# A change to a kernel

A Trainium2 kernel in Tile. Each change is traced through the code before it is run; then its result is given, and at the end why.

## The inputs

From the reference program:

~~~python
D_MODEL = 1024
BATCH = 1
SEQ = 256
DEPTH = 1
MLA_HEADS = 8
MLA_NOPE = 64
MLA_ROPE = 32
MLA_QK = MLA_NOPE + MLA_ROPE
MLA_V = 64
MLA_W = MLA_HEADS * MLA_V
MLA_Q_RANK = 256
MLA_KV_RANK = 128
ROPE_THETA = 10000.0
Q_BLOCK = 128
RWKV_HEADS = 8
RWKV_N = 64
RWKV_W = RWKV_HEADS * RWKV_N
DECAY_LORA = 64
AAA_LORA = 64
GATE_LORA = 128
MIX_W = MLA_W + RWKV_W
MLA_IN = MLA_Q_RANK + MLA_KV_RANK + MLA_ROPE
RWKV_IN = 3 * RWKV_W + DECAY_LORA + AAA_LORA + GATE_LORA
IN_W = MLA_IN + RWKV_IN
N_GROUPS = 4
EXPERTS_PER_GROUP = 8
N_EXPERTS = N_GROUPS * EXPERTS_PER_GROUP
TOP_K = 2
D_EXPERT = 256
NORM_EPS = 1e-6
LNX_EPS = 64e-5
DEPTH_2 = 2
D_PLE = 256
D_POOL = 512
D_CONV = D_MODEL - D_POOL
POOL_WINDOWS = (2, 4, 8, 16)
N_POOL_GROUPS = len(POOL_WINDOWS)
POOL_GROUP_DIM = D_POOL // N_POOL_GROUPS
CONV_WIDTH = 31
D_IN_PROJ = D_POOL + 2 * D_CONV
D_FF_DENSE = 2816
N_EXPERTS_2 = 8
D_FF_EXPERT = 3584
N_DENSE = (DEPTH_2 + 1) // 2
N_MOE = DEPTH_2 // 2
LN_EPS = 1e-5
def setup_inputs(seed=0):
    out = dict(first_inputs(seed))
    for name, value in second_inputs(seed + 1).items():
        if name != "x":
            out[name + "_2"] = value
    return out
def setup_inputs(seed=0):
    import zlib
    import numpy as np
    out = dict(_drawn_inputs(seed))
    spreads = {}
    factors = {'g_cq': 39.512,
     'rw_k_k': 44.671,
     'rw_k_a': 3.895,
     'rw_lnx_g': 7.944,
     'rw_lnx_b': 34.814,
     'b_group': 39.959,
     'b_expert': 22.173,
     'pool_scale_2': 5.848,
     'conv_b_2': 6.229,
     'conv_ln_g_2': 21.887,
     'conv_ln_b_2': 24.998,
     'g_kn': 16.512,
     'g_ckv': 3.293,
     'g_qn': 3.153,
     'g_mla_out': 6.902,
     'g_ffn': 4.526}
    for name, (base, spread) in spreads.items():
        noise = np.random.default_rng([zlib.crc32(name.encode()), seed]).standard_normal(out[name].shape)
        drawn = base * np.exp(spread * noise) if base else spread * noise
        out[name] = __import__('jax').numpy.asarray(drawn.astype(out[name].dtype))
    for name, factor in factors.items():
        out[name] = (out[name] * factor).astype(out[name].dtype)
    return out
~~~

## The kernel

This version passes the check below. Parts that the changes do not touch are left out, as marked.

~~~python
import math
from contextlib import ExitStack
import concourse.bass as bass
import concourse.tile as tile
from concourse import mybir
from concourse.masks import make_identity
F32 = mybir.dt.float32
F32R = mybir.dt.float32r
I32 = mybir.dt.int32
U32 = mybir.dt.uint32
AF = mybir.ActivationFunctionType
ALU = mybir.AluOpType
AX = mybir.AxisListType
PSUM = bass.MemoryType.PSUM
ADD, SUB, MUL = ALU.add, ALU.subtract, ALU.mult
MAX, MIN, EQ = ALU.max, ALU.min, ALU.is_equal
P = 128
D = 1024
KC = D // P
NT = 2
TOK = 256
# ... lines 22 to 27 left out
class Kern:
# ... lines 29 to 35 left out
    def psum(self, ctx, bufs=8, name="ps"):
        return ctx.enter_context(self.tc.tile_pool(name=name, bufs=bufs, space=PSUM))
    def ps(self, pool=None):
        return (pool or self.ps_pool).tile([P, 512], F32, tag="ps", name=self.nm("ps"))
    def t(self, pool, shape, dt=F32, tag=None, bufs=None):
        n = self.nm(tag or "t")
        if tag is None:
            tag = n
        kw = {} if bufs is None else {"bufs": bufs}
        return pool.tile(list(shape), dt, tag=tag, name=n, **kw)
# ... lines 46 to 49 left out
        self.one = self.c([P, 1])
        nc.vector.memset(self.one, 1.0)
        self.ident = self.c([P, P])
        make_identity(nc, self.ident)
        self.ones_r, self.upper_r = self.c([P, P], F32R), self.c([P, P], F32R)
# ... lines 55 to 58 left out
    def stream_pools(self, ctx, raw=6, split=3, side="left"):
        tc = self.tc
        self.raw = ctx.enter_context(tc.tile_pool(name="raw", bufs=raw, reuse_waits="tile", side=side))
        self.spl = ctx.enter_context(tc.tile_pool(name="spl", bufs=split, reuse_waits="tile", side=side))
    def load(self, src, kc, n, room=None, queue=None, parts=1):
        r = self.t(self.raw, [P, kc, n], F32, tag="raw") if room is None else room.rearrange("p (k n) -> p k n", k=kc)
        for i in range(parts):
            o = (slice(None), slice(i * kc // parts, (i + 1) * kc // parts))
            self.loaded = (queue or self.nc.sync).dma_start(r[o], src.rearrange("(k p) n -> p k n", p=P)[o]).ins
        return r
    def split(self, src, shape=None, hi=None, lo=None, parts=1, engine=None):
        nc = self.nc
        if hi is None:
            shape = shape or list(src.shape)
            hi = self.t(self.spl, shape, F32R, tag="whi")
            lo = self.t(self.spl, shape, F32R, tag="wlo")
        parts = min(parts, src.shape[1]) if len(src.shape) > 2 else 1
        n = src.shape[1] // parts
        for i in range(parts):
            o = (slice(None), slice(i * n, (i + 1) * n))
            self.last = [nc.scalar.activation(hi[o], src[o], AF.Copy).ins,
                         (engine or nc.vector).tensor_tensor(lo[o], src[o], hi[o], op=SUB).ins]
        return hi, lo
    def behind(self, after):
        ctx = ExitStack()
        for i in after or ():
            ctx.enter_context(self.tc.issue_after(i))
        return ctx
    def mm3(self, out, a, b, first, last):
        mm = self.nc.tensor.matmul
        mm(out, a[0], b[0], start=first, stop=False)
        mm(out, a[0], b[1], start=False, stop=False)
        return mm(out, a[1], b[0], start=False, stop=last).ins
    def warm(self, func, after=None):
        src = self.one if after is None else after
        o = self.c([P, 1])
        self.nc.scalar.activation(o, src, func, scale=0.0, bias=self.one)
    def columns(self, pool, items, tmp):
        nc = self.nc
        out, group, rows = {}, [], 0
# ... lines 99 to 107 left out
        for group, rows in groups:
# ... lines 109 to 125 left out
    def transpose_rows(self, rows, hi, lo, col=None, bias=None, full=None):
# ... lines 127 to 139 left out
def mixer1(K, a, x, late, beside):
    nc, tc = K.nc, K.tc
    with ExitStack() as ctx:
        def open_pool(name, bufs=1, side="left"):
# ... lines 144 to 152 left out
        K.ps_pool = K.psum(ctxA)
        T = lambda shape, dt=F32: K.t(pool, shape, dt)
        L = lambda shape, dt=F32: K.t(poolL, shape, dt)
        A = lambda shape, dt=F32: K.t(poolA, shape, dt)
        W = lambda shape, tag, dt=F32, bufs=None: K.t(tmp, shape, dt, tag=tag, bufs=bufs)
        WB = lambda shape, tag, dt=F32, bufs=None: K.t(tmpB, shape, dt, tag=tag, bufs=bufs)
        WC = lambda shape, tag, dt=F32, bufs=None: K.t(tmpC, shape, dt, tag=tag, bufs=bufs)
        WA = lambda shape, tag, dt=F32, bufs=None: K.t(tmpA, shape, dt, tag=tag, bufs=bufs)
# ... lines 161 to 165 left out
        early = [w_in(1952)]
# ... lines 167 to 175 left out
        hT = (A([P, KC, TOK], F32R), A([P, KC, TOK], F32R))
        K.transpose_rows(xr, hT[0], hT[1], col=cols["g_mix"])
# ... lines 178 to 259 left out
        halves = [K.split(early[1 + h]) for h in range(2)]
# ... lines 261 to 272 left out
        sg = A([P, NT, 512])
# ... lines 274 to 378 left out
        K.ps_pool = K.psum(ctx, 4, "ps1")
# ... lines 380 to 401 left out
        for cc in (C1, C2, C3):
# ... lines 403 to 423 left out
        K.roots = []
# ... lines 425 to 691 left out
        ahead = [w_o(0, h, nc.gpsimd) for h in range(2)]
# ... lines 693 to 701 left out
    def finish():
        for nh in range(2):
            ps = [K.ps() for _ in range(NT)]
            for h in range(2):
                w = ahead[h] if nh == 0 else w_o(nh, h)
                for t in range(NT):
                    for c in range(4):
                        cc = 4 * h + c
                        K.mm3(ps[t], tuple(z[:, cc, t * P:(t + 1) * P] for z in cat),
                              tuple(z[:, c, :] for z in w), cc == 0, cc == KC - 1)
            for t in range(NT):
                o = x[:, t, nh * 512:(nh + 1) * 512]
                nc.vector.tensor_tensor(o, ps[t], o, op=ADD)
    return finish
def iota_row(K, pool, n, base=0, dt=F32):
    nc = K.nc
    it = K.t(pool, [P, n], I32, tag=f"ioti{n}", bufs=1)
    nc.gpsimd.iota(it, pattern=[[1, n]], base=base, channel_multiplier=0)
# ... lines 720 to 725 left out
    W = lambda shape, tag, dt=F32: K.t(pool, shape, dt, tag=tag, bufs=2)
# ... lines 727 to 732 left out
def top2_weights(K, pool, m8, f8, iota, comb, scale=None):
    nc = K.nc
    n = comb.shape[-1]
    W = lambda shape, tag, dt=F32: K.t(pool, shape, dt, tag=tag, bufs=2)
    d, w1, w2, c1 = W([P, 1], "d"), W([P, 1], "w1"), W([P, 1], "w2"), W([P, n], "c1")
# ... lines 738 to 746 left out
    nc.vector.tensor_tensor(comb, comb, c1, op=ADD)
def moe1_small(K, a, pool):
    nc = K.nc
    T = lambda shape: K.t(pool, shape)
    E = 32
# ... lines 752 to 760 left out
def moe1(K, a, x, wpool, small, beside=None, cap=32):
    nc, tc = K.nc, K.tc
    E, F = 32, 256
    with ExitStack() as ctx:
        def open_pool(name, bufs=1):
            return ctx.enter_context(tc.tile_pool(name=name, bufs=bufs, reuse_waits="tile", side="right"))
        pool, tmp, more = open_pool("e1"), open_pool("e1t", 2), open_pool("e1w", 2)
        T = lambda shape, dt=F32: K.t(pool, shape, dt)
        W = lambda shape, tag, dt=F32, bufs=None: K.t(tmp, shape, dt, tag=tag, bufs=bufs)
        wr, br, gp = small
        iota = iota_row(K, pool, 32)
        slots = iota
# ... lines 773 to 797 left out
        ps = K.ps()
        for k in range(KC):
            nc.tensor.matmul(ps[:36, :TOK], wr[:, k, :], tT[:, k, :], start=(k == 0), stop=(k == KC - 1))
        lT = W([P, TOK], "sg", bufs=1)[:36, :]
        nc.vector.tensor_copy(lT, ps[:36, :TOK])
        lg = K.ps()
# ... lines 804 to 810 left out
        A, comb, slot, over = T([P, NT, E], F32R), T([P, NT, E]), T([P, NT, E]), T([P, NT, E])
# ... lines 812 to 835 left out
        ps = K.ps()
# ... lines 837 to 840 left out
        def hots(e0):
            h = W([P, NT, 8, 32], "hot", F32R)
            for t in range(NT):
                eq = nc.vector.tensor_tensor(h[:, t], slots.unsqueeze(1).to_broadcast([P, 8, 32]),
                                             slot[:, t, e0:e0 + 8].unsqueeze(2).to_broadcast([P, 8, 32]), op=EQ).ins
            return h.rearrange("p t e s -> p t (e s)"), eq
# ... lines 847 to 857 left out
        ps = K.ps()
        for t in range(NT):
            nc.tensor.matmul(ps[:, :E], K.ones_r, A[:, t, :], start=(t == 0), stop=(t == 1))
        most, mosti = T([P, 1]), T([P, 1], I32)
# ... lines 862 to 904 left out
        acc = [K.ps() for _ in range(4)]
        xg, gu = None, []
        for g in range(8):
# ... lines 908 to 969 left out
            for h in range(2):
                dh = (W([P, 512], "dhi", F32R, 1), W([P, 512], "dlo", F32R, 1))
# ... lines 972 to 983 left out
        for t in range(NT):
            for h in range(2):
                o = x[:, t, h * 512:(h + 1) * 512]
                nc.vector.tensor_tensor(o, acc[2 * t + h], o, op=ADD)
AHEAD = (0, 2, 2, 2, 2, 2, 3, 0)
ALPHA = 4.0 ** 0.25
PARTS = 4
CV = 1
NV = 3
# ... lines 993 to 999 stand in the diff
    def room(self, pool, xg_bufs):
        self.pool, self.xg_bufs = pool, xg_bufs
        self.pw = self.T([P, NT, D])
    def phase(self, name, f, *args):
        with self.K.tc.tile_pool(name=name, bufs=2, reuse_waits="tile") as self.tmp:
            f(*args)
    def T(self, shape, dt=F32):
        return self.K.t(self.pool, shape, dt)
    def W(self, shape, tag, dt=F32, bufs=None):
        return self.K.t(self.tmp, shape, dt, tag=tag, bufs=bufs)
    def pair(self, shape=(P, KC, TOK)):
        return tuple(self.K.t(self.pool, list(shape), F32R, tag=tag) for tag in ("xTh", "xTl"))
    def params(self, pool, brief, tmp):
        K, a = self.K, self.a
# ... lines 1014 to 1022 left out
        K, nc = self.K, self.K.nc
# ... lines 1024 to 1042 left out
        K, nc = self.K, self.K.nc
        self.rc = self.W([P, 4, TOK], "rc", bufs=1)
        cnt = iota_row(K, self.tmp, 16, base=1)
# ... lines 1046 to 1051 left out
    def rows_T(self, hl, tiles=range(NT)):
        K, nc = self.K, self.K.nc
        for t in tiles:
            for q in range(2):
                ps = K.ps()
                for c in range(4):
                    cc = 4 * q + c
                    nc.tensor.transpose(ps[:, c * P:(c + 1) * P], self.x[:, t, cc * P:(cc + 1) * P], K.ident)
                o = lambda z: z[:, 4 * q:4 * q + 4, t * P:(t + 1) * P]
                K.split(ps.rearrange("p (c t) -> p c t", c=4), hi=o(hl[0]), lo=o(hl[1]))
    def feat(self, hl, wh, m, ps):
        K = self.K
# ... lines 1064 to 1072 left out
    def rows_out(self, hl, src, acc, halves=(0, 1), ahead={}, hook=None, at=0, cols=(0, 1)):
        K = self.K
        after, ws = None, {}
        for q in halves:
            for n, (t, h) in enumerate(((0, 0), (0, 1), (1, 0), (1, 1)) if q or at else ((0, 0), (1, 0), (0, 1), (1, 1))):
                if h not in cols:
                    continue
                if (q, h) not in ws:
                    with K.behind(after):
                        ws[q, h] = ahead[q, h] if (q, h) in ahead else self.quarter(src, q, h)
                parts = len(acc[t]) - 1 if h else 1
                for p in range(parts):
                    i = slice(p * 512 // parts, (p + 1) * 512 // parts)
                    for c in range(4):
                        cc = 4 * q + c
                        K.mm3(acc[t][h + p][:, :512 // parts], tuple(z[:, cc % z.shape[1], t * P:(t + 1) * P] for z in hl),
                              tuple(z[:, c, i] for z in ws[q, h]), cc == 0, cc == KC - 1)
# ... lines 1090 to 1098 stand in the diff
        for t in range(NT):
            yield t
            st = self.W([P, 2, 6], "bst")
            for h in range(2):
                o = x[:, t, h * 512:(h + 1) * 512]
                if acc is not None:
                    nc.vector.scalar_tensor_tensor(o, o, ALPHA, acc[t][h], op0=MUL, op1=ADD)
                nc.vector.bn_stats(st[:, h, :], o)
            mv = self.W([P, 2], "mv")
            nc.vector.bn_aggr(mv, st.rearrange("p a b -> p (a b)"))
            rs = K.rstd(self.tmp, mv[:, 1:2], 1, 1e-5)
            for h in range(2):
                i = slice(h * 512, (h + 1) * 512)
                nc.vector.scalar_tensor_tensor(x[:, t, i], x[:, t, i], mv[:, 0:1], gb[0][:, i], op0=SUB, op1=MUL)
                K.applied = [nc.vector.scalar_tensor_tensor(x[:, t, i], x[:, t, i], rs, gb[1][:, i], op0=MUL, op1=ADD).ins]
        yield NT
    def mixer(self, l):
        K, nc, a, x = self.K, self.K.nc, self.a, self.x
# ... lines 1117 to 1125 left out
        xT = self.pair()
# ... lines 1127 to 1129 left out
        first = K.last
# ... lines 1131 to 1133 left out
        pw = self.W([P, 4 * TOK], "cbtl", bufs=1)[:, :2 * TOK].rearrange("p (a d) -> p a d", a=4)
        nc.sync.dma_start(pw, a["pool_w_2"][l].rearrange("g c d -> c g d"))
        ds = []
# ... lines 1137 to 1205 left out
        ps = K.ps()
# ... lines 1207 to 1212 left out
        acc = [[K.ps() for _ in range(2)] for _ in range(NT)]
        half = lambda h: self.rows_out(cat, a["w_out_2"][l], acc, (0,), {(0, h): self.quarter(a["w_out_2"][l], 0, h)}, cols=(h,))
        half(0)
        ps = K.ps()
# ... lines 1217 to 1228 left out
        pT = self.ple_rows(l)
        w = [K.split(K.load(a["conv_pw_2"][l], 4, 512), parts=PARTS)]
        cat = [self.W([P, 4 * TOK], tag, F32R, 1).rearrange("p (c t) -> p c t", c=4) for tag in ("cbth", "cbtl")]
        for m in range(4):
            ps = K.ps()
            self.feat(sp, w, m, ps[:, :TOK])
            K.split(ps[:, :TOK], hi=cat[0][:, m, :], lo=cat[1][:, m, :])
# ... lines 1236 to 1242 stand in the diff
        self.xT = self.pair()
        for t in range(NT):
            self.rows_T(self.xT, (t,))
            self.after = K.last
    def ple_part(self, l):
        K = self.K
        w = K.load(self.a["ple_w_2"][l], 2, D)
# ... lines 1250 to 1252 left out
        hi = [self.W([P, 32, 32], "dg", F32R, 2).rearrange("p q c -> p (q c)") for _ in range(2)]
        lo = [self.W([P, 4 * (TOK + 28)], "v4", F32R, V4B)[:, :D] for _ in range(2)]
        for c in range(2):
            K.split(w[:, c, :], hi=hi[c], lo=lo[c])
        self.ple_w = (hi, lo)
    def ple_rows(self, l):
        K, nc, a = self.K, self.K.nc, self.a
        pr = [self.W([P, 256], "pd", bufs=4) for _ in range(NT)]
        for t in range(NT):
            nc.scalar.dma_start(pr[t], a["p_2"][l, 0, t * P:(t + 1) * P, :])
        pT = self.W([P, 4, TOK], "rc", F32R, 1)
        pT = (pT[:, 0:2, :], pT[:, 2:4, :])
        for t in range(NT):
# ... lines 1266 to 1286 stand in the diff
        if l:
            xT = self.xT
            ahead = {(0, h): K.split(K.load(gate[0:512, h * 512:(h + 1) * 512], 4, 512), parts=PARTS, engine=nc.gpsimd) for h in range(2)}
            acc = [[K.ps() for _ in range(2 + t)] for t in range(NT)]
            self.rows_out(xT, gate, acc, ahead=ahead, hook=lambda: self.rows_T(xT, (1,)), at=1)
        else:
            xT = self.pair()
            acc = [[K.ps() for _ in range(2)] for _ in range(NT)]
            self.rows_T(xT, (0,))
            self.rows_out(xT, gate, acc, hook=lambda: self.rows_T(xT, (1,)))
        for t, c0, n in ((0, 0, 512), (0, 512, 512), (1, 0, 512)) + (((1, 512, 256), (1, 768, 256)) if l else ((1, 512, 512),)):
# ... lines 1298 to 1304 left out
    def dense(self):
        K, nc, a = self.K, self.K.nc, self.a
        xT, after = self.xT, self.after
        acc = [[K.ps() for _ in range(2)] for _ in range(NT)]
        nf = 2816 // P
        todo = None
        for f in range(nf + 1):
            u, m = divmod(f, 2)
            if f < nf:
# ... lines 1314 to 1320 left out
                sg, hd = self.W([P, TOK], "fsg"), self.W([P, TOK], "fhd")
# ... lines 1322 to 1326 left out
            if todo is not None:
                f_, hh_ = todo
                if f_ % 2 == 0:
                    with K.behind(after if f_ == 0 else None):
                        w2 = K.split(K.load(a["dense_w2_2"][0, f_ * P:f_ * P + 256, :], 2, D))
                for t in range(NT):
                    for h in range(2):
                        K.mm3(acc[t][h], tuple(z[:, t * P:(t + 1) * P] for z in hh_),
                              tuple(z[:, f_ % 2, h * 512:(h + 1) * 512] for z in w2), f_ == 0, f_ == nf - 1)
            todo = (f, hh)
        for _ in self.norm(acc, "ln2_g_2", "ln2_b_2", 0):
# ... lines 1338 to 1349 stand in the diff
            n = 0
            for z in self.wr:
                for r in xT:
                    for k in range(KC):
                        nc.tensor.matmul(ps[:E, t * P:(t + 1) * P], z[:, k, :], r[:, k, t * P:(t + 1) * P],
                                         start=(n == 0), stop=(n == 4 * KC - 1))
                        n += 1
        xs = self.pair((P, NT, D))
# ... lines 1358 to 1372 stand in the diff
        tops = [top2(K, self.tmp, lt[:, t, :], iota, A[:, t, :]) for t in range(NT)]
        with K.behind([tops[1][2]]):
# ... lines 1375 to 1392 stand in the diff
                for i in range(2):
# ... lines 1394 to 1474 stand in the diff
                for i in range(2):
# ... lines 1476 to 1490 stand in the diff
                sg = b0[:, 1536:]
                w = b1[:, :1024]
                hd, hT = b1[:, 1024:1536], b1[:, 1536:]
                sl, cb, ci = self.W([P, NT, E], "fsl", bufs=1), self.W([P, NT, E], "fcb", bufs=1), self.W([P, E], "fci", F32, 1)
                def rows(src, q):
                    nc.gpsimd.dma_start(w.rearrange("p (k n) -> p k n", k=2), src[q * 256:(q + 1) * 256, :].rearrange("(k p) n -> p k n", p=P))
                def half(src):
                    for q in range(4):
                        rows(src, q)
                        for c in range(2):
                            nc.tensor.matmul(ps, g[:, 2 * q + c, :], w[:, c * 512:(c + 1) * 512], start=(q + c == 0), stop=(q + c == 4))
                for r0 in range(cap, TOK, P):
# ... lines 1503 to 1505 left out
                    with tc.For_i(0, E, 1) as e:
# ... lines 1507 to 1509 left out
                        with tc.If(ne_ > r0):
# ... lines 1511 to 1518 left out
                                        n_ += 1
                                nc.vector.tensor_copy(g[:, k, :], ps[:, :P])
                            for t in range(NT):
# ... lines 1522 to 1528 stand in the diff
                                half(pick("exp_w3_2")[:, i])
                                nc.vector.tensor_tensor(hd, sg, ps, op=MUL)
                                for c in range(4):
                                    nc.tensor.transpose(ps[:, c * P:(c + 1) * P], hd[:, c * P:(c + 1) * P], K.ident)
                                nc.vector.tensor_copy(hT, ps)
                                for h in range(2):
                                    for q in range(2):
                                        rows(pick("exp_w2_2")[i, h * 512:(h + 1) * 512], q)
                                        for c in range(2):
                                            cc = 2 * q + c
# ... lines 1539 to 1541 left out
                                    for t in range(NT):
                                        nc.tensor.matmul(ps, hotT[:, t, :], sg, start=True, stop=True)
# ... lines 1544 to 1546 left out
                            s2 = self.W(shp, "fsh", bufs=2)
                            nc.vector.tensor_copy(s2, z)
                            nc.vector.tensor_copy(z[:, :, 0:E - 1], s2[:, :, 1:E])
# ... lines 1550 to 1609 stand in the diff
        K = Kern(nc, tc, ctx)
        x = K.c([P, NT, D])
        for t in range(NT):
            nc.sync.dma_start(x[:, t, :], a["x"][0, t * P:(t + 1) * P, :])
        K.base_consts()
        B = Block2(K, a, x)
        b2c = ctx.enter_context(tc.tile_pool(name="b2c", bufs=1))
        c0 = ctx.enter_context(ExitStack())
        m1c = c0.enter_context(tc.tile_pool(name="m1c", bufs=1))
        with ExitStack() as late:
            small = []
            def beside(tmp):
# ... lines 1622 to 1624 left out
            c1 = ctx.enter_context(ExitStack())
            K.ps_pool, K.ps_f = K.psum(c1, 6), K.psum(c1, 2, "psf")
            wpool = c1.enter_context(tc.tile_pool(name="wp", bufs=5, reuse_waits="tile"))
            K.t(wpool, [P, 2, D], F32, tag="dn0", bufs=2)
            w_out()
        moe1(K, a, x, wpool, small, B.fill_taps)
        c1.close()
        c0.close()
# ... lines 1633 to 1647 stand in the diff
        'pool_w_2', 'pool_scale_2', 'conv_w_2', 'conv_b_2', 'conv_ln_g_2', 'conv_ln_b_2', 'conv_pw_2', 'w_out_2',
        'ln1_g_2', 'ln1_b_2', 'dense_w1_2', 'dense_w3_2', 'dense_w2_2', 'router_w_2', 'exp_w1_2', 'exp_w3_2',
        'exp_w2_2', 'ln2_g_2', 'ln2_b_2', 'ple_gate_w_2', 'ple_w_2']
_OUT = ((1, 256, 1024), 'float32')
def kernel(**inputs):
# ... lines 1653 to 1657 left out
    for name in _INS:
        a = _np.ascontiguousarray(inputs[name])
        arrays[f"in_{name}_dram"] = a
        args[name] = nc.dram_tensor(f"in_{name}_dram", a.shape, mybir.dt.from_np(a.dtype), kind="ExternalInput").ap()
# ... lines 1662 to 1667 left out
~~~

## The check

Each version is built for the chip and then run in the instruction-level simulator with its race detector on. The run must end, and the outputs must be finite and agree with the reference within bounds. A version can fail by a data race, a semaphore race, a deadlock, NaN or inf, wrong values, a read of memory that it has not written, or a refusal by the build. The simulator fills memory that was never written with NaN and refuses most reads of bytes that still belong to an earlier tile. Tile gives a tile its slot at its first write; tiles of one tag take their slots in the order in which the code first writes them, while other ready work may be reordered; a deadlock over slots is found when the kernel is built. The race detector takes semaphore waits and drains, with what follows from them, as order. Queue order serves between TensorE's matmuls and transposes, except in the row-tile case below; on another engine it does not order a compute instruction's write after an earlier compute instruction's read, whatever the distance. It also counts as data races, when nothing orders them, two engines on one PSUM bank and 32-partition quadrant, reads included; two matmuls from different row tiles of one tiling mode into one bank and quadrant; and two Pool instructions in which different Q7 cores both read or both write the same 16 partitions, the cores being counted from each operand's start partition. A wait on an engine's compute instruction covers its earlier compute instructions. Most reads of SBUF or PSUM bytes last written under another tensor's name are refused, padding included.

## Change 1, to the kernel above

~~~diff
--- before.py
+++ after.py
@@ -993,7 +993,7 @@
 V4B = 2
 WHO = "avapavapavapavap"
 ORD = (0, 1, 2, 3)
-EX = 60
+RAW = 6
 class Block2:
     def __init__(self, K, a, x):
         self.K, self.a, self.x = K, a, x
@@ -1090,9 +1090,9 @@
                 if hook and n == at:
                     hook()
                     hook, after = None, K.last
-    def norm(self, acc, gname, bname, l, tags=("lng", "lnb"), sizes=(D, D), bufs=1, after=None):
+    def norm(self, acc, gname, bname, l, tags=("lng", "lnb"), sizes=(D, D), bufs=1, after=None, gb=None):
         K, nc, a, x = self.K, self.K.nc, self.a, self.x
-        gb = [self.W([P, n], tag, bufs=bufs)[:, :D] for tag, n in zip(tags, sizes)]
+        gb = gb or [self.W([P, n], tag, bufs=bufs)[:, :D] for tag, n in zip(tags, sizes)]
         with K.behind(after):
             for z, n in zip(gb, (gname, bname)):
                 (nc.sync if after else nc.scalar).dma_start(z, a[n][l:l + 1, :].to_broadcast([P, D]))
@@ -1236,7 +1236,7 @@
         self.rows_out(cat, a["w_out_2"][l], acc, (1,))
         if l:
             self.ple_part(l)
-        for t in range(1 if l else 2):
+        for t in range(NT):
             self.ple_products(t, tuple(z[:, :, t * P:(t + 1) * P] for z in pT))
         for _ in self.norm(acc, "ln1_g_2", "ln1_b_2", l, ("upad", "cy"), (4 * (TOK + 16), 4 * TOK)):
             pass
@@ -1266,21 +1266,17 @@
             ps = K.ps()
             for c in range(2):
                 nc.tensor.transpose(ps[:, c * P:(c + 1) * P], pr[t][:, c * P:(c + 1) * P], K.ident)
-            if l and t:
-                nc.scalar.activation(self.pw[:, 1, :256], ps[:, :256], AF.Copy)
-            else:
-                K.split(ps[:, :256].rearrange("p (c t) -> p c t", c=2), hi=pT[0][:, :, t * P:(t + 1) * P], lo=pT[1][:, :, t * P:(t + 1) * P])
+            K.split(ps[:, :256].rearrange("p (c t) -> p c t", c=2), hi=pT[0][:, :, t * P:(t + 1) * P], lo=pT[1][:, :, t * P:(t + 1) * P])
         return pT
-    def ple_products(self, t, pT, halves=(0, 1)):
+    def ple_products(self, t, pT):
         K, nc = self.K, self.K.nc
         of = lambda z, c, i: z[c][:, i] if isinstance(z, list) else z[:, c, i]
-        for h in halves:
+        for h in range(2):
             i = slice(h * 512, (h + 1) * 512)
             ps = K.ps()
             for c in range(2):
-                m = K.mm3(ps, tuple(z[:, c, :] for z in pT), tuple(of(z, c, i) for z in self.ple_w), c == 0, c == 1)
+                K.mm3(ps, tuple(z[:, c, :] for z in pT), tuple(of(z, c, i) for z in self.ple_w), c == 0, c == 1)
             nc.scalar.activation(self.pw[:, t, i], ps, AF.Copy)
-        return [m]
     def ple(self, l, out=None):
         K, nc, a, x = self.K, self.K.nc, self.a, self.x
         gate = a["ple_gate_w_2"][l]
@@ -1338,12 +1334,20 @@
             pass
     def moe(self, cap=P):
         K, nc, tc, a, x = self.K, self.K.nc, self.K.tc, self.a, self.x
-        E, NS = 8, 7
+        E, NS, HALF = 8, 2, P // 2
+        MS, R = 1792, 7
+        BANKS = ((0, 512), (512, 512), (1024, 512), (1536, 256))
         iota = iota_row(K, self.pool, P)
-        spare = lambda i: self.W([P, KC * TOK], ("xgh1", "xgl1", "xw")[i % 8 - 5], F32, 1)
-        early = {5: K.load(a["exp_w1_2"][0, 0, 512:1024, 512:1024], 4, 512, spare(5), nc.scalar),
-                 6: K.load(a["exp_w3_2"][0, 0, 0:512, 512:1024], 4, 512, spare(6), nc.scalar),
-                 7: K.load(a["exp_w3_2"][0, 0, 512:1024, 512:1024], 4, 512, spare(7), nc.scalar)}
+        both = self.T([P, HALF])
+        nc.vector.tensor_tensor(both, K.ident[:, 0::2], K.ident[:, 1::2], op=ADD)
+        spare = self.W([P, 2 * KC * TOK], "xg1", F32, 1)
+        up_of = lambda n, e, s, k: a[n][0, e, k * P:(k + 1) * P, s * MS:(s + 1) * MS]
+        def down_of(e, s, j):
+            o = s * MS + j // 4 * (MS // 2)
+            rows = a["exp_w2_2"][0, e, o:o + MS // 2, :].rearrange("(p r) d -> p (r d)", r=R)
+            return rows[:, j % 4 * MS:(j % 4 + 1) * MS]
+        early = {("exp_w3_2", 0, 0, 2 + i): K.load(up_of("exp_w3_2", 0, 0, 2 + i), 1, MS,
+                                                   spare[:, i * KC * TOK:i * KC * TOK + MS], nc.scalar) for i in range(2)}
         xT = self.xT
         ps = K.ps()
         for t in range(NT):
@@ -1358,15 +1362,11 @@
         for t in range(NT):
             rows = [nc.scalar.activation(xs[0][:, t, :], x[:, t, :], AF.Copy).ins]
         nc.gpsimd.tensor_tensor(xs[1][:, 0, :], x[:, 0, :], xs[0][:, 0, :], op=SUB)
-        pT = [self.W([P, 512], tag, F32R, 1).rearrange("p (c t) -> p c t", c=2)[:, :, :P] for tag in ("hTh", "hTl")]
-        K.split(self.pw[:, 1, :256].rearrange("p (c t) -> p c t", c=2), hi=pT[0], lo=pT[1])
         lT = self.W([P, 512], "sg", bufs=1)[:E, :TOK]
         nc.vector.tensor_copy(lT, ps[:E, :TOK])
         lg = K.ps()
         for t in range(NT):
-            turn = nc.tensor.transpose(lg[:, t * E:(t + 1) * E], lT[:, t * P:(t + 1) * P], K.ident[:E, :E]).ins
-        with K.behind([turn]):
-            beside = self.ple_products(1, pT, (0,))
+            nc.tensor.transpose(lg[:, t * E:(t + 1) * E], lT[:, t * P:(t + 1) * P], K.ident[:E, :E])
         lt = self.W([P, NT, E], "lt")
         nc.vector.tensor_copy(lt, lg[:, :NT * E].rearrange("p (t e) -> p t e", t=2))
         A, comb, slot = self.T([P, NT, E], F32R), self.T([P, NT, E]), self.T([P, NT, E])
@@ -1375,18 +1375,20 @@
             nc.vector.tensor_tensor(xs[1][:, 1, :512], x[:, 1, :512], xs[0][:, 1, :512], op=SUB)
         nc.gpsimd.tensor_tensor(xs[1][:, 1, 512:], x[:, 1, 512:], xs[0][:, 1, 512:], op=SUB)
         ps = K.ps()
-        with K.behind(beside):
-            nc.tensor.matmul(ps[:, :2 * E], K.upper_r, A.rearrange("p t e -> p (t e)"), start=True, stop=False)
-            ranks = nc.tensor.matmul(ps[:, E:2 * E], K.ones_r, A[:, 0, :], start=False, stop=True).ins
-        with K.behind([ranks]):
-            beside = self.ple_products(1, pT, (1,))
+        nc.tensor.matmul(ps[:, :2 * E], K.upper_r, A.rearrange("p t e -> p (t e)"), start=True, stop=False)
+        nc.tensor.matmul(ps[:, E:2 * E], K.ones_r, A[:, 0, :], start=False, stop=True)
+        for t in range(NT):
+            nc.tensor.matmul(ps[:, 2 * E:3 * E], K.ones_r, A[:, t, :], start=(t == 0), stop=(t == 1))
         nc.vector.scalar_tensor_tensor(slot, ps[:, :2 * E].rearrange("p (t e) -> p t e", t=2), 1.0, A.bitcast(F32), op0=ADD, op1=MUL)
         nc.vector.tensor_scalar(slot, slot, -1.0, None, op0=ADD)
+        cnt, cnti = self.T([P, E]), self.T([P, E], I32)
+        nc.scalar.activation(cnt, ps[:, 2 * E:3 * E], AF.Copy)
         slots = iota
         if cap < P:
             slots = self.T([P, P])
             nc.gpsimd.tensor_copy(slots, iota)
             nc.gpsimd.memset(slots[:, cap:], -7.0)
+        twice = slots[:, :HALF].unsqueeze(2).to_broadcast([P, HALF, 2])
         def gather(hots, n, g):
             for k in range(KC):
                 ps = K.ps()
@@ -1394,81 +1396,90 @@
                     for t in range(NT):
                         nc.tensor.matmul(ps[:, i * n:(i + 1) * n], xs[i][:, t, k * P:(k + 1) * P], hots(t),
                                          start=(t == 0), stop=(t == NT - 1))
-                nc.scalar.activation(g[0][:, k, :n], ps[:, :n], AF.Copy)
-                nc.vector.tensor_copy(g[1][:, k, :n], ps[:, n:2 * n])
-        count = [0]
-        def load(src, kc, n, parts=1):
-            i = count[0]
-            count[0] += 1
-            if i in early:
-                return early[i]
-            return K.load(src, kc, n, spare(i) if i % 8 > 4 and (i < EX or i % 8 == 7) else None, parts=parts)
-        half_of = lambda n, e, s, q: a[n][0, e, q * 512:(q + 1) * 512, s * 512:(s + 1) * 512]
-        def half(name, e, g, off, s):
-            ps = K.ps()
-            for q in range(2):
-                w = first.pop(0) if first else K.split(load(half_of(name, e, s, q), 4, 512))
-                for c in range(4):
-                    cc = 4 * q + c
-                    K.mm3(ps, tuple(z[:, cc, off:off + P] for z in g), tuple(z[:, c, :] for z in w),
-                          cc == 0, cc == KC - 1)
-            return ps
-        def hidden(pg, pu, last):
-            sg, hd = self.W([P, 512], "sg", bufs=1), self.W([P, 512], "hd", bufs=1)
-            nc.scalar.activation(sg, pg, AF.Silu)
-            nc.vector.tensor_tensor(hd, sg, pu, op=MUL)
-            return hd
-        def turned(hd):
-            pt = K.ps()
-            for c in range(4):
-                nc.tensor.transpose(pt[:, c * P:(c + 1) * P], hd[:, c * P:(c + 1) * P], K.ident)
-            hT = (self.W([P, 512], "hTh", F32R, 1), self.W([P, 512], "hTl", F32R, 1))
-            return K.split(pt, hi=hT[0], lo=hT[1])
-        rows_of = lambda e, s, q: a["exp_w2_2"][0, e, s * 512 + q * 256:s * 512 + (q + 1) * 256, :]
-        def down(e, hT, acc, s, last=False):
-            for q in range(2):
-                parts = 2 if last and q else 1
-                w = K.split(load(rows_of(e, s, q), 2, D, parts), parts=parts)
-                for c in range(2):
-                    for h in range(2):
-                        cc = 2 * q + c
-                        K.mm3(acc[h], tuple(z[:, cc * P:(cc + 1) * P] for z in hT),
-                              tuple(z[:, c, h * 512:(h + 1) * 512] for z in w),
-                              s == 0 and cc == 0, s == NS - 1 and cc == 3)
-        def back(d, hotT, t):
-            ps = K.ps()
-            for i in range(2):
-                nc.tensor.matmul(ps, hotT[:, t, :], d[i], start=(i == 0), stop=(i == 1))
-            return ps
-        def add(ps, weight, t, h):
-            o = x[:, t, h * 512:(h + 1) * 512]
-            nc.vector.scalar_tensor_tensor(o, ps, weight(t), o, op0=MUL, op1=ADD)
-        def finish(acc, hotT, weight, last):
-            if last:
-                ds = [K.split(acc[h]) for h in range(2)]
-                K.warm(AF.Sqrt, ds[1][0][:, 0:1].bitcast(F32))
-                ps = [[back(ds[h], hotT, t) for h in range(2)] for t in range(NT)]
-                self.xT = self.pair()
-                for t in self.norm(None, "ln2_g_2", "ln2_b_2", 1, ("xgh0", "xgl0"), (KC * TOK,) * 2, after=[K.loaded]):
-                    if t == 1:
-                        self.rows_T(self.xT, (0,))
-                    if t < NT:
-                        with K.behind(K.applied if t else None):
-                            for h in range(2):
-                                add(ps[t][h], weight, t, h)
-                return
-            for h in range(2):
-                d = K.split(acc[h], hi=self.W([P, 512], "dh", F32R, 1), lo=self.W([P, 512], "dl", F32R, 1))
-                yield
-                for t in range(NT):
-                    add(back(d, hotT, t), weight, t, h)
-        def transposed(hots):
-            ps = K.ps()
+                nc.scalar.activation(g[:, k, :n, 0], ps[:, :n], AF.Copy)
+                nc.vector.tensor_copy(g[:, k, :n, 1], ps[:, n:2 * n])
+        mm = nc.tensor.matmul
+        def arms(e, f):
+            with tc.If(many[e] > HALF) as c:
+                f(False)
+            with c.Else():
+                f(True)
+        def piece(few, rows, w, i, to, first, last, cut):
+            if few:
+                few_rows = rows[:, :HALF, :].rearrange("p s i -> p (s i)")
+                n = i.stop - i.start
+                for o in range(0, n, 256 if cut else n):
+                    m = 256 if cut else n
+                    for q in range(2):
+                        mm(to[:, o:o + m], few_rows, w[q][:, i.start + o:i.start + o + m], start=first and o == 0 and q == 0, stop=last and o + m == n and q == 1)
+            else:
+                for q, (a_, b_) in enumerate(((0, 0), (0, 1), (1, 0))):
+                    mm(to, rows[:, :, a_], w[b_][:, i], start=first and q == 0, stop=last and q == 2)
+        def up(few, e, g, to, k, w):
+            for b, (o, n) in enumerate(BANKS):
+                piece(few, g[:, k, e % 2 * P:e % 2 * P + P, :], w, slice(o, o + n), to[b][:, :n], k == 0, k == KC - 1, b < 2)
+        def down(few, s, hT, acc, j, w):
+            c0, c, cuts, n = j % 4 * MS, j % 4 * MS, 0, 0
+            while c < c0 + MS:
+                c1 = min((c // 512 + 1) * 512, c0 + MS)
+                r, h = divmod(c // 512, 2)
+                i, to = slice(c - c0, c1 - c0), acc[h][:, c % 512:c % 512 + c1 - c]
+                if j < 4:
+                    cut = c1 - c == 512 and cuts < 2
+                    cuts += cut
+                    piece(few, hT[0][:, r], w, i, to, s == 0 and r == 0, False, cut)
+                else:
+                    o = slice(n % 2 * HALF, n % 2 * HALF + HALF) if few else slice(0, P)
+                    mm(to[o], hT[1][:, R + r, :HALF if few else P], w[0][:, i], start=False, stop=s == NS - 1 and r == R - 1)
+                c, n = c1, n + 1
+        def turn(few, rows, pt, c0):
+            for c in range(c0, min(c0 + 4, 2 * R)):
+                z = rows[:, c // R * (MS // 2) + c % R:(c // R + 1) * (MS // 2):R]
+                if few:
+                    mm(pt[:, (c - c0) * P:(c - c0) * P + HALF], z, both, start=True, stop=True)
+                else:
+                    nc.tensor.transpose(pt[:, (c - c0) * P:(c - c0 + 1) * P], z, K.ident)
+        def transposed(e, h):
+            ps = K.ps()
+            two = self.W([P, 512], "sg", bufs=1)[:, :TOK].rearrange("p (t q) -> p t q", t=NT)
             for t in range(NT):
-                nc.tensor.transpose(ps[:, t * P:(t + 1) * P], hots(t).bitcast(F32), K.ident)
+                nc.vector.tensor_scalar(two[:, t, :].rearrange("p (s i) -> p s i", i=2), twice, slot[:, t, e:e + 1], None, op0=EQ)
+            arms(e, lambda few: [nc.tensor.transpose(ps[:, t * P:(t + 1) * P], two[:, t, :] if few else
+                                                     h[:, t, e % 2, :].bitcast(F32), K.ident) for t in range(NT)])
             hotT = self.W([P, NT, P], "hotT", F32R, 1)
             nc.vector.tensor_copy(hotT, ps[:, :TOK].rearrange("p (t q) -> p t q", t=2))
             return hotT
+        def back(d, hotT, t, ps):
+            for i in range(2):
+                mm(ps, hotT[:, t, :], d[i], start=(i == 0), stop=(i == 1))
+            return ps
+        def add(e, ps, t, h):
+            o = x[:, t, h * 512:(h + 1) * 512]
+            nc.vector.scalar_tensor_tensor(o, ps, comb[:, t, e:e + 1], o, op0=MUL, op1=ADD)
+        def ended(acc, h, bufs=1):
+            return K.split(acc[h], hi=self.W([P, 512], "dh", F32R, 1), lo=self.W([P, 512], "dl", F32R, 1))
+        def finish(e, acc, hotT):
+            for h in range(2):
+                d = ended(acc, h)
+                yield
+                ps = [back(d, hotT, t, K.ps()) for t in range(NT)]
+                for t in range(NT):
+                    add(e, ps[t], t, h)
+            yield
+        def finish_last(e, acc, hotT):
+            z = self.W([P, MS], "gs", F32R, 1)
+            ds = [ended(acc, 0), K.split(acc[1], hi=z[:, :512], lo=z[:, 512:1024])]
+            K.warm(AF.Sqrt, ds[1][0][:, 0:1].bitcast(F32))
+            ps = [[back(ds[h], hotT, t, K.ps()) for h in range(2)] for t in range(NT)]
+            self.xT = self.pair()
+            gb = self.W([P, 2 * KC * TOK], "xg0", F32, 1)
+            for t in self.norm(None, "ln2_g_2", "ln2_b_2", 1, after=[K.loaded], gb=[gb[:, :D], gb[:, D:2 * D]]):
+                if t == 1:
+                    self.rows_T(self.xT, (0,))
+                if t < NT:
+                    with K.behind(K.applied if t else None):
+                        for h in range(2):
+                            add(e, ps[t][h], t, h)
         def hots(e):
             h = self.W([P, NT, 2, P], "hot", F32R)
             for t in range(NT):
@@ -1476,15 +1487,15 @@
                     self.hot = [nc.vector.tensor_scalar(h[:, t, i, :], slots, slot[:, t, e + i:e + i + 1], None, op0=EQ).ins]
             return h
         def pair_of(e, h):
-            one = str(e // 2 % 2)
-            g = tuple(self.W([P, KC * TOK], tag + one, F32R, 1).rearrange("p (k t) -> p k t", k=KC) for tag in ("xgh", "xgl"))
+            g = self.W([P, 2 * KC * TOK], f"xg{e // 2 % 2}", F32R, 1).rearrange("p (k t i) -> p k t i", i=2, k=KC)
             gather(lambda t: h[:, t].rearrange("p e s -> p (e s)"), 2 * P, g)
             return g, h
         def past():
             ps = K.ps()
             n = nc.values_load(mosti[0:1, 0:1], min_val=0, max_val=TOK)
             with tc.If(n > cap):
-                b0, b1 = (self.W([P, KC * TOK], tag, F32, 1) for tag in ("xgh0", "xgl0"))
+                b0 = self.W([P, 2 * KC * TOK], "xg0", F32, 1)
+                b0, b1 = b0[:, :KC * TOK], b0[:, KC * TOK:]
                 g = b0[:, :1024].rearrange("p (k s) -> p k s", k=KC)
                 h2 = b0[:, 1024:1280].rearrange("p (t s) -> p t s", t=NT)
                 hotT = b0[:, 1280:1536].rearrange("p (t s) -> p t s", t=NT)
@@ -1522,7 +1533,7 @@
                                 nc.tensor.transpose(ps[:, t * P:(t + 1) * P], h2[:, t, :], K.ident)
                             nc.vector.tensor_copy(hotT, ps[:, :TOK].rearrange("p (t q) -> p t q", t=2))
                             pick = lambda n_: a[n_][0, bass.ds(e, 1)].rearrange("e k f -> (e k) f")
-                            for s in range(NS):
+                            for s in range(7):
                                 i = slice(s * 512, (s + 1) * 512)
                                 half(pick("exp_w1_2")[:, i])
                                 nc.scalar.activation(sg, ps, AF.Silu)
@@ -1550,60 +1561,116 @@
                         s3 = self.W([P, E], "fs3", bufs=1)
                         nc.vector.tensor_copy(s3, ci)
                         nc.vector.tensor_copy(ci[:, 0:E - 1], s3[:, 1:E])
-        rest = iter(())
         h = hots(0)
-        first = []
-        for n in ("exp_w1_2", "exp_w3_2"):
-            for q in range(2):
-                with K.behind(rows + self.hot if first[1:] else None):
-                    first.append(K.split(load(half_of(n, 0, 0, q), 4, 512), parts=PARTS,
-                                         engine=None if len(first) == 2 else nc.gpsimd))
-        with K.behind(beside):
-            gs = {0: pair_of(0, h)}
+        nc.vector.tensor_copy(cnti, cnt)
+        def take(n, e, s, k, **how):
+            if n == "down":
+                w = K.load(down_of(e, s, k), 1, MS)
+                return k, [z[:, 0] for z in (K.split(w) if k < 4 else (w,))]
+            w = early.get((n, e, s, k))
+            if w is None:
+                w = K.load(up_of(n, e, s, k), 1, MS)
+            hl = K.split(w.rearrange("p k (b q) -> p (k b) q", b=4), **how)
+            return k, [z.rearrange("p b q -> p (b q)") for z in hl]
+        jobs = []
+        for i in range(E * NS + 1):
+            e, s = divmod(i, NS)
+            if i < E * NS:
+                jobs += [(n, e, s, q) for n in ("exp_w1_2", "exp_w3_2") for q in range(0, KC, 2)]
+            if i:
+                jobs += [("down", *divmod(i - 1, NS), q) for q in range(0, 8, 2)]
+        taken = {}
+        def ahead(n):
+            if n < len(jobs) and n not in taken:
+                name, e, s, q = jobs[n]
+                taken[n] = [take(name, e, s, q + i) for i in range(2)]
+        for n in range(2):
+            name, e, s, q = jobs[n]
+            taken[n] = []
+            for i in range(2):
+                with K.behind(rows + self.hot if n or i else None):
+                    taken[n].append(take(name, e, s, q + i, parts=PARTS, engine=None if (n, i) == (1, 0) else nc.gpsimd))
+        gs = {0: pair_of(0, h)}
         for t in range(NT):
             with K.behind(K.last):
                 top2_weights(K, self.tmp, *tops[t][:2], iota, comb[:, t, :])
                 nc.gpsimd.tensor_scalar(x[:, t, :], x[:, t, :], ALPHA, None, op0=MUL)
-        ps = K.ps()
-        for t in range(NT):
-            nc.tensor.matmul(ps[:, :E], K.ones_r, A[:, t, :], start=(t == 0), stop=(t == 1))
-        most, cnt = self.T([P, 1]), self.T([P, E])
-        mosti, cnti = self.T([P, 1], I32), self.T([P, E], I32)
-        nc.vector.tensor_copy(cnt, ps[:, :E])
+        most, mosti = self.T([P, 1]), self.T([P, 1], I32)
         nc.vector.tensor_reduce(most, cnt, axis=AX.X, op=MAX)
         nc.vector.tensor_copy(mosti, most)
-        nc.vector.tensor_copy(cnti, cnt)
-        accs = {}
-        def second(e, s, hd):
-            hT = turned(hd)
-            if s == NS - 1:
-                hotT = transposed(lambda t: gs[e // 2][1][:, t, e % 2, :])
-            yield
-            if s == 0:
-                accs[e] = [K.ps() for _ in range(2)]
-            down(e, hT, accs[e], s, e == E - 1 and s == NS - 1)
-            if s == NS - 1:
-                ends[0] = finish(accs[e], hotT, lambda t: comb[:, t, e:e + 1], e == E - 1)
-                next(ends[0], None)
-            yield
-        ends = [iter(())]
-        for i in range(E * NS):
-            e, s = divmod(i, NS)
-            if (e, s) == (E - 2, 1):
+        many = [nc.values_load(cnti[0:1, e:e + 1], engines=[mybir.EngineType.PE], min_val=0, max_val=TOK,
+                               skip_runtime_bounds_check_because="counts of the rows, 0 to 256, made above") for e in range(E)]
+        ups, hT, accs, ends = {}, {}, {}, iter(())
+        def turned(i, c, pts):
+            n = min(4, 2 * R - c) * P
+            if c == 0:
+                hT[i] = (self.W([P, R, P, 2], "hT", F32R, 1), self.W([P, 2 * R, P], "hd", F32, 1))
+            hl, hd = hT[i][0], hT[i][1].rearrange("p c s -> p (c s)")
+            o = slice(c * P, c * P + n)
+            sg = self.W([P, 512], "sg", bufs=1)
+            nc.scalar.activation(sg[:, :n], pts[0][:, :n], AF.Silu)
+            nc.vector.tensor_tensor(hd[:, o], sg[:, :n], pts[1][:, :n], op=MUL)
+            m = min(n, R * P - c * P)
+            if m > 0:
+                o = slice(c * P, c * P + m)
+                flat = hl.rearrange("p c s i -> p (c s) i")
+                K.split(hd[:, o], hi=flat[:, o, 0], lo=flat[:, o, 1])
+        def evict(banks, tag):
+            z = self.W([P, MS], tag, F32, 1)
+            for b, (o, n) in enumerate(BANKS):
+                nc.scalar.activation(z[:, o:o + n], banks[b][:, :n], AF.Copy)
+            return z
+        for n, (name, e, s, q) in enumerate(jobs):
+            ahead(n + 1)
+            i = NS * e + s
+            tiles = taken.pop(n)
+            if name == "down":
+                if s == 0 and q == 0:
+                    accs[e] = [K.ps() for _ in range(2)]
+                if i == E * NS - 1 and q == 0:
+                    for c in range(0, 2 * R, 4):
+                        pts = [K.ps() for _ in range(2)]
+                        arms(e, lambda few: [turn(few, rows, pt, c) for rows, pt in zip(ups[i], pts)])
+                        turned(i, c, pts)
+                arms(e, lambda few: [down(few, s, hT[i], accs[e], *t) for t in tiles])
+                if s == NS - 1 and q == 4:
+                    hotT = transposed(e, gs[e // 2][1])
+                if s == NS - 1 and q == 6:
+                    if e == E - 1:
+                        finish_last(e, accs.pop(e), hotT)
+                    else:
+                        ends = finish(e, accs.pop(e), hotT)
+                        next(ends)
+                continue
+            first = name == "exp_w1_2"
+            if (e, s, q, first) == (E - 2, 1, 0, True):
                 past()
+            if q == 0:
+                banks = [K.ps() for _ in range(4)]
             g = gs[e // 2][0]
-            pg = half("exp_w1_2", e, g, (e % 2) * P, s)
-            next(ends[0], None)
-            next(rest, None)
-            pu = half("exp_w3_2", e, g, (e % 2) * P, s)
-            next(ends[0], None)
-            hd = hidden(pg, pu, i == E * NS - 1)
-            if e % 2 and s == NS - 2 and e + 1 < E:
-                gs[e // 2 + 1] = pair_of(e + 1, hots(e + 1))
-            next(rest, None)
-            rest = second(e, s, hd)
-        for _ in rest:
-            pass
+            before = first and i > 0
+            if before:
+                pts = [K.ps() for _ in range(2)]
+            if before and NS * ((i - 1) // NS) != NS * e:
+                arms(e, lambda few: [up(few, e, g, banks, *t) for t in tiles])
+                arms((i - 1) // NS, lambda few: [turn(few, rows, pt, 2 * q) for rows, pt in zip(ups[i - 1], pts)])
+            else:
+                def f(few):
+                    up(few, e, g, banks, *tiles[0])
+                    if before:
+                        for rows, pt in zip(ups[i - 1], pts):
+                            turn(few, rows, pt, 2 * q)
+                    up(few, e, g, banks, *tiles[1])
+                arms(e, f)
+            if before:
+                turned(i - 1, 2 * q, pts)
+            if q == 6:
+                z = evict(banks, "gs" if first else "us")
+                ups.setdefault(i, []).append(z)
+                if not first and e % 2 and s == NS - 1 and e + 1 < E:
+                    gs[e // 2 + 1] = pair_of(e + 1, hots(e + 1))
+            if first and q in (2, 6):
+                next(ends, None)
 def whole(tc, a, out):
     nc = tc.nc
     with ExitStack() as ctx:
@@ -1633,15 +1700,19 @@
         K.ps_pool = K.psum(ctx, name="ps4")
         with ExitStack() as c2:
             pool = c2.enter_context(tc.tile_pool(name="b2", bufs=1, reuse_waits="tile"))
-            K.stream_pools(c2, 6, 4)
             B.room(pool, 2)
-            for l in range(2):
-                B.phase(f"mix{l}", B.mixer, l)
-                if l == 0:
-                    B.phase("ffn", B.dense)
-                else:
-                    B.phase("moe", B.moe)
-                B.phase(f"ple{l}", B.ple, l, out if l else None)
+            with ExitStack() as c3:
+                K.stream_pools(c3, 6, 4)
+                B.phase("mix0", B.mixer, 0)
+                B.phase("ffn", B.dense)
+                B.phase("ple0", B.ple, 0)
+                B.phase("mix1", B.mixer, 1)
+            with ExitStack() as c3:
+                K.stream_pools(c3, RAW, 4)
+                B.phase("moe", B.moe)
+            with ExitStack() as c3:
+                K.stream_pools(c3, 6, 4)
+                B.phase("ple1", B.ple, 1, out)
 _INS = ['x', 'positions', 'g_mix', 'w_in', 'g_cq', 'w_uq', 'g_ckv', 'w_uk', 'w_uv', 'g_qn', 'g_kn', 'g_mla_out',
         'rw_mu', 'rw_w0', 'rw_w2', 'rw_a0', 'rw_a2', 'rw_g2', 'rw_k_k', 'rw_k_a', 'rw_r_k', 'rw_lnx_g', 'rw_lnx_b',
         'w_o', 'g_ffn', 'w_group', 'b_group', 'w_expert', 'b_expert', 'w_gate', 'w_up', 'w_down', 'p_2', 'w_in_2',
~~~

### Trace

1. The diff, in its order.
 - `EX` becomes `RAW = 6`.
 - `norm` takes `gb`.
 - `mixer` calls `ple_products` for both row tiles; `ple_rows` always splits into `pT`; `ple_products` loses `halves` and its return value.
 - `moe` head: `NS = 2`, `HALF = 64`, `MS = 1792`, `R = 7`, `both` [128, 64], `spare` on tag `xg1`, `early` for two `exp_w3_2` chunks.
 - Ranks: counts go to columns 16..23 of the ranks bank; `cnt` and `cnti` move up; `twice` is new.
 - `gather` writes hi and lo interleaved, `g[:, k, :n, 0/1]`.
 - New `arms`, `piece`, `up`, `down`, `turn`, `transposed`, `finish`, `finish_last`, with a branch on `many[e] > HALF`.
 - `past` uses one `xg0` tile cut in two, and the literal 7.
 - The main loop runs over `jobs` with `taken`, `turned`, `evict`.
 - `whole` opens the stream pools three times.

2. `norm` and the PLE hunks. `gb = gb or [...]`: in `finish_last` both slices lie in the `xg0` tile, 4096 columns, and `[:, :D]`, `[:, D:2 * D]` are written by DMA before the tensor ops read them. The removed `pw[:, 1, :256]` detour has no remaining reader, since `moe` drops its `K.split(self.pw...)` as well. Closed.

3. Ranks bank. The first matmul, start=True, writes columns 0..15; the second, start=False, columns 8..15. The counts matmuls write columns 16..23, with start=True at t=0. That clears the bank's bits, not its data, and the rank group is already complete. The t=1 matmul finds its own bits set and adds. Closed.

4. `xg` slots. `early` holds chunks 2 and 3 in `xg1`; job 5 consumes them. `gs[1]` takes `xg1` at the end of expert 1. `gs[2]` takes `xg0` at expert 3, `gs[3]` takes `xg1` at expert 5. `past` at (6, 1) takes `xg0`, whose last use is expert 5. No cycle appears.

5. PSUM slots. During a gate job: four `banks`, two `pts`, two `acc`, that is 8 of 8. `next(ends)` runs after `turned` has read `pts`, so the two tiles for `back` have slots. `evict` frees the four before the `exp_w3_2` banks are written. `transposed` comes in the down phase, when only `acc` is held. Closed.

6. `up`, few arm. `rows[:, :HALF, :].rearrange("p s i -> p (s i)")` gives 128 stationary columns, column 2s+i. For banks 0 and 1 the cuts are 0..255 and 256..511; start is only on o == 0 and q == 0, later cuts find clear bits and overwrite. All 128 partitions and all 512 columns are written, 256 in bank 3. `evict` reads `[:, :n]`, matching. Closed.

7. `turn`, few arm. `mm(pt[:, (c - c0) * P:(c - c0) * P + HALF], z, both, ...)`: with c0 = 0, c = 0..3 it writes columns 0..63, 128..191, 256..319, 384..447. The else arm transposes into all 128 columns of each chunk. Which columns are then read?
 `turned` stands outside the branch: `n = min(4, 2 * R - c) * P` is 512 at c = 0, and `nc.scalar.activation(sg[:, :n], pts[0][:, :n], AF.Silu)` reads 0..511; the multiply reads `pts[1][:, :n]` likewise. At c = 12, n = 256, with 64..127 and 192..255 unwritten. Is there a memset or another writer for columns 64..127 of a chunk? `pts = [K.ps() for _ in range(2)]` are fresh tiles in a rotating pool, and `K.ps` writes nothing. start=True clears bits over the bank, not data, as the Trainium skill's PSUM page says, so it writes no bytes there either. The columns keep what an earlier tile of that bank left, under its name, and the check refuses that read. That later uses take only `:HALF` does not undo the read.

8. Is the few arm taken? 256 rows with two choices make 512 assignments over 8 experts, mean 64. Counts cannot all exceed 64, since 8 × 65 = 520 > 512. So at least one expert has at most 64 rows, its `many[e] > HALF` is false, and f(True) runs. The read in step 7 is therefore reached on every input.

9. `down`, few arm, j ≥ 4. For j < 4, `few_rows` puts slot s on partitions 2s and 2s+1 of `acc`. `both` sums rows 2s and 2s+1, so column s of `hT[1]` is slot s. Then `mm(to[o], hT[1][:, R + r, :HALF ...` writes partition s, or 64+s, with slot s. `transposed` builds `two` from `twice`, which assigns partition p to slot p // 2. So slot 10's second half lands on partition 10, read back as slot 5, or on 74, read as slot 37. Half of the hidden rows go to wrong tokens: a value fault.

10. Weight indices. `down_of` lays row o + 7p + r at column r·1024 + d; `turn` takes columns c % 7 with step 7 from c // 7 · 896. They agree. j = 0 covers r = 0 whole and r = 1 up to column 1791; j = 1 starts inside r = 1, h = 1, column 256. start is on r == 0 and s == 0 only, once per bank. Closed.

11. Column-half outputs at partitions 0..63 and 64..127 use all 128 rows of the array, so no two row tiles meet in one bank. The branch registers come from `cnti`, written before `values_load`. The SBUF total cannot be formed from the printed lines.

12. Weighing. Two faults are certain, given step 8. The read of unwritten columns of `pts` comes first, in the first `turned` of an expert with at most 64 rows, and should stop the run. The misplaced slots in step 9 are a value fault, behind that read. The forecast is a refused read of bytes that still hold another tile's data.

Verdict before the run: it reads memory that it has not written, or goes out of bounds (chance of passing: 4 in 100).

### Result

The version read memory that it had not written, or went out of bounds.

~~~text
RuntimeError: Attempt to read data for psum tensor ps_1813_11956 (id: 525) accessed memory that's potentially conflicting with
  - ps_1761_11522 (line 39, 
~~~

## Trying a fix

Step 7 names this fault: `ps_1813_11956`, likely one of `pts`, is read over bytes of `ps_1761_11522`; the message is cut after `line 39`. The few arm must define all 128 columns. Step 9's misplaced slots need a zero-interleaved second half, so `turn` supplies both, and `down` follows.

~~~diff
--- before.py
+++ after.py
@@ -1339,6 +1339,7 @@
         BANKS = ((0, 512), (512, 512), (1024, 512), (1536, 256))
         iota = iota_row(K, self.pool, P)
-        both = self.T([P, HALF])
-        nc.vector.tensor_tensor(both, K.ident[:, 0::2], K.ident[:, 1::2], op=ADD)
+        both = K.t(self.pool, [P, HALF, 2], F32, tag=f"ioti{P}", bufs=1)
+        nc.vector.tensor_tensor(both[:, :, 0], K.ident[:, 0::2], K.ident[:, 1::2], op=ADD)
+        nc.vector.memset(both[:, :, 1], 0.0)
         spare = self.W([P, 2 * KC * TOK], "xg1", F32, 1)
         up_of = lambda n, e, s, k: a[n][0, e, k * P:(k + 1) * P, s * MS:(s + 1) * MS]
@@ -1420,5 +1421,5 @@
                 piece(few, g[:, k, e % 2 * P:e % 2 * P + P, :], w, slice(o, o + n), to[b][:, :n], k == 0, k == KC - 1, b < 2)
         def down(few, s, hT, acc, j, w):
-            c0, c, cuts, n = j % 4 * MS, j % 4 * MS, 0, 0
+            c0, c, cuts = j % 4 * MS, j % 4 * MS, 0
             while c < c0 + MS:
                 c1 = min((c // 512 + 1) * 512, c0 + MS)
@@ -1430,12 +1431,16 @@
                     piece(few, hT[0][:, r], w, i, to, s == 0 and r == 0, False, cut)
                 else:
-                    o = slice(n % 2 * HALF, n % 2 * HALF + HALF) if few else slice(0, P)
-                    mm(to[o], hT[1][:, R + r, :HALF if few else P], w[0][:, i], start=False, stop=s == NS - 1 and r == R - 1)
-                c, n = c1, n + 1
+                    mm(to, hT[1][:, R + r, :], w[0][:, i], start=False, stop=s == NS - 1 and r == R - 1)
+                c = c1
         def turn(few, rows, pt, c0):
             for c in range(c0, min(c0 + 4, 2 * R)):
                 z = rows[:, c // R * (MS // 2) + c % R:(c // R + 1) * (MS // 2):R]
                 if few:
-                    mm(pt[:, (c - c0) * P:(c - c0) * P + HALF], z, both, start=True, stop=True)
+                    o = (c - c0) * P
+                    if c < R:
+                        for i in range(2):
+                            mm(pt[:, o + i * HALF:o + (i + 1) * HALF], z, both[:, :, i], start=True, stop=True)
+                    else:
+                        mm(pt[:, o:o + P], z, both.rearrange("p s i -> p (s i)"), start=True, stop=True)
                 else:
                     nc.tensor.transpose(pt[:, (c - c0) * P:(c - c0 + 1) * P], z, K.ident)
~~~

Every column that `turned` reads is now written in either arm. In chunks 7 to 13 slot s stands in column 2s beside a zero, whose SiLU product is zero, so `down` meets the partition order of `twice`. The matrix takes 512 bytes in the slot of `ioti128`, which is likely free once the iota is converted. A fault hidden behind the early stop remains the larger risk; passing is more likely than not. Chance of passing: 66 in 100.

The patched version passed the check.

The run confirms that the patched version passes the check; it was not run on a chip. The patch cures the fault, and gives up the few arm's 64-column stationary operand in the second half of `down`. In chunks 0 to 6 the added zero columns serve the check alone, since the few arm of `down` still takes only `:HALF` there. "The few arm must define all 128 columns" is too strong: a read of only the written columns in that arm would serve too. Nor is the zero interleaving the only mend of step 9: any partition order that both halves of `down` share with `two` would do. The `ioti128` slot rests on left-out lines of `iota_row`. No run tested the two mends apart.

## Why change 1 failed

The rule comes from the check: most reads of bytes that still belong to an earlier tile are refused, so such a read after a branch needs the bytes that it reads written first on every path that can run, before the branch, in its arms or between the branch and the read. Before the change no branch stood here: the old `turned` transposed four whole chunks into `pt`, and `K.split(pt, ...)` read just those 512 columns.

On a chip (not run) this read alone does no harm. The code feeds only `:HALF` of `hT` to later few-arm matmuls, so the stale columns reach no output.

The trace in hindsight. The forecast was right, by the right cause. Step 7 decided it by comparing the columns written in the few arm with `n` in `turned`; step 8 made it certain.

Step 9's second fault stands in the failing code by reading alone, since the run stopped before any output was compared. The patched version does not have it: the second half of `down` now writes all 128 partitions in both arms, and in the few arm it puts slot s on partition 2s and zero products on 2s + 1, as `twice` expects. Step 11 left the SBUF total open; the results show only that both versions built.

To carry over. When one arm of a branch writes a narrower part of a tile than the other arm, compare what is written on each path, before the branch and in the arm, with every read that stands after the branch and is shared by both arms.
